# A change to a kernel

A Trainium2 kernel in Tile. Each change is traced through the code before it is run; then its result is given, and at the end why.

## The inputs

From the reference program:

~~~python
D_MODEL = 1024
BATCH = 1
SEQ = 512
DEPTH = 1
HEAD_DIM = 64
N_ATTN_HEADS = 8
ATTN_WIDTH = N_ATTN_HEADS * HEAD_DIM
DILATED_BRANCHES = ((128, 1), (512, 4), (2048, 16))
N_SSD_HEADS = 4
SSD_HEAD_DIM = 64
SSD_WIDTH = N_SSD_HEADS * SSD_HEAD_DIM
SSD_GROUPS = 2
SSD_STATE = 128
CONV_WIDTH = 4
SSD_CHUNK = 128
CONV_CH = SSD_WIDTH + 2 * SSD_GROUPS * SSD_STATE
N_MEM_HEADS = 4
MEM_WIDTH = N_MEM_HEADS * HEAD_DIM
N_MEM = 256
MIX_WIDTH = ATTN_WIDTH + SSD_WIDTH + MEM_WIDTH
N_IN_COLS = 3 * ATTN_WIDTH + SSD_WIDTH + CONV_CH + N_SSD_HEADS + MEM_WIDTH
N_BUCKETS = 32
MAX_DISTANCE = 2048
N_EXPERTS = 16
N_EXPERT_GROUPS = 4
EXPERTS_PER_GROUP = N_EXPERTS // N_EXPERT_GROUPS
TOP_K = 2
D_EXPERT = 1024
ALPHA = (2 * DEPTH) ** 0.25
BETA = (8 * DEPTH) ** -0.25
LN_EPS = 1e-5
RMS_EPS = 1e-5
kernel_name = 'hybrid_dilated_ssd_memory_moe'
~~~

The reference program's inputs, by name, type and shape:

~~~text
x: float32 [1, 512, 1024]
mem: float32 [1, 256, 1024]
w_in: float32 [1, 1024, 2820]
w_out: float32 [1, 1024, 1024]
rel_bias: float32 [32, 8]
conv_w: float32 [1, 4, 768]
conv_b: float32 [1, 768]
dt_bias: float32 [1, 4]
a_log: float32 [1, 4]
d_skip: float32 [1, 4]
ssd_norm_w: float32 [1, 256]
w_mem_kv: float32 [1, 1024, 512]
mem_bias: float32 [1, 4, 256]
ln1_g: float32 [1, 1024]
ln1_b: float32 [1, 1024]
ln2_g: float32 [1, 1024]
ln2_b: float32 [1, 1024]
w_router: float32 [1024, 16]
b_router: float32 [16]
w_gate: float32 [1, 16, 1024, 1024]
w_up: float32 [1, 16, 1024, 1024]
w_down: float32 [1, 16, 1024, 1024]
~~~

## The kernel

This version passes the check below. Parts that the changes do not touch are left out, as marked.

~~~python
import math
from contextlib import ExitStack, nullcontext
import concourse.bass as bass
import concourse.tile as tile
from concourse import mybir
from concourse.masks import make_identity
from concourse._compat import with_exitstack
F32 = mybir.dt.float32
F32R = mybir.dt.float32r
BF16 = mybir.dt.bfloat16
I32 = mybir.dt.int32
U32 = mybir.dt.uint32
AF = mybir.ActivationFunctionType
OP = mybir.AluOpType
AX = mybir.AxisListType
# ... lines 16 to 23 left out
        self.rows, self.groups, self.slots = rows, groups, rows * groups
        self.tiles = 128 // rows
# ... lines 26 to 29 left out
HEAVY, LIGHT = Kind(32, 3), Kind(64, 1)
# ... lines 31 to 37 left out
class Plan:
# ... lines 39 to 41 left out
    def add(self, eng, cost, emit, deps=(), use=(), prio=0.0, lag=0.12, wait=0.0):
        self.ops.append((eng, cost, emit, [d for d in deps if d is not None], use, prio, lag, wait))
        return len(self.ops) - 1
    def run(self):
# ... lines 46 to 52 left out
        while pending:
            best = None
            for i in pending:
                eng, cost, emit, deps, use, prio, lag, wait = self.ops[i]
# ... lines 57 to 67 left out
            eng, cost, emit, deps, use, prio, lag, _ = self.ops[i]
# ... lines 69 to 80 left out
def kernel_body(ctx, tc, x, mem, w_in, w_out, rel_bias, conv_w, conv_b, dt_bias, a_log, d_skip,
# ... lines 82 to 84 left out
    V, S, G, T = nc.vector, nc.scalar, nc.gpsimd, nc.tensor
# ... lines 86 to 89 left out
    NR, NR2, NR3, NR4, NQ = 8, 4, 3, 4, 6
    cst = ctx.enter_context(tc.tile_pool(name="cst", bufs=1))
    raws = ctx.enter_context(tc.tile_pool(name="raws", bufs=NR))
    his = ctx.enter_context(tc.tile_pool(name="his", bufs=4))
    los = ctx.enter_context(tc.tile_pool(name="los", bufs=4))
    rawm = ctx.enter_context(tc.tile_pool(name="rawm", bufs=NR2))
# ... lines 96 to 98 left out
    dram = ctx.enter_context(tc.tile_pool(name="dram", bufs=1, space=DRAM))
    banks = [pp]
    def bank(tag):
        if banks[0] is None:
            return mis("ps_g")
        return pp.tile([128, 512], F32, name=tag, tag=tag)
# ... lines 105 to 110 left out
    def bcast(ap_row, n, name, pool=cst, tag=None):
        t = pool.tile([128, n], F32, name=name, tag=tag or name)[:, :n]
        nc.gpsimd.dma_start(t, bass.AP(tensor=ap_row.tensor, offset=ap_row.offset, ap=[[0, 128], [1, n]]))
        return t
# ... lines 115 to 118 left out
    i16 = cst.tile([128, 16], F32)
    G.iota(i16, pattern=[[1, 16]], base=0, channel_multiplier=0, allow_small_or_imprecise_dtypes=True)
# ... lines 121 to 135 left out
    oneb = cst.tile([128, 128], BF16)
    G.memset(oneb, 1.0)
    NJ = -(-512 // HEAVY.slots)
    tie = cst.tile([128, 16], F32)
    G.iota(tie, pattern=[[-1, 16]], base=15, channel_multiplier=0, allow_small_or_imprecise_dtypes=True)
# ... lines 141 to 153 left out
        r = raws.tile([128, 1040], F32, name="raw")
# ... lines 155 to 182 left out
    xbuf = dram.tile([512, 1024], F32)
    es1 = ExitStack()
    esk = ExitStack()
    mixt = [rawm.tile([128, 1024], F32, name="raw").rearrange("p (a n) -> p a n", a=2) for _ in range(4)]
# ... lines 187 to 228 left out
        T.matmul(p, ah, bh, start=first, stop=False, skip_group_check=True)
        T.matmul(p, ah, bl, start=False, stop=False, skip_group_check=True)
        T.matmul(p, al, bh, start=False, stop=last, skip_group_check=True)
# ... lines 232 to 240 left out
    blks = [raws.tile([128, 1040], F32, name="raw") for _ in range(2)]
# ... lines 242 to 261 left out
    add = plan.add
    came, got = [], {}
# ... lines 264 to 266 left out
    def moved(key, tag, n, what, prio, cost=0.107):
        src, hi, lo, dst, deps = what
        def tr(i):
# ... lines 270 to 285 left out
        got[key] = [None, None]
# ... lines 287 to 290 left out
        b = add("DVE", 0.05 + n * 0.00106, lambda: V.tensor_sub(part(1, los, "lo"), v, got[key][0].bitcast(F32)), [a],
                [("hl", key)], prio, 0.2)
        return [a, b]
    def mem_kv(k, cost):
        w, kk = (k, 0) if k < 2 else (k // 2 + 1, k % 2)
        def mm(i, b):
            h, l = got["w", w]
            c = slice(b * 128, (b + 1) * 128)
            o = a2[i][:, b * 256:(b + 1) * 256]
            if i == 0:
                mm3(o, h[:, kk, c], l[:, kk, c], mh[:, k, :], ml[:, k, :], k == 0 and b == 0, k == 7)
            else:
                mm3(o, mh[:, k, c], ml[:, k, c], h[:, kk, 256:], l[:, kk, 256:], k == 0 and b == 0, k == 7)
# ... lines 304 to 375 left out
        def f(b, p):
            t = xbc[:, j, :]
            S.activation(t, p, AF.Identity, bias=cb[:, j:j + 1], scale=cw[:, 3, j:j + 1])
            for w in range(3):
                d = 3 - w
                V.scalar_tensor_tensor(t[:, d:], p[:, :512 - d], cw[:, w, j:j + 1], t[:, d:], op0=OP.mult, op1=OP.add)
# ... lines 382 to 402 left out
        nc.gpsimd.dma_start(mb, bass.AP(tensor=mem_bias.tensor, offset=mem_bias[0, h].offset, ap=[[0, 128], [1, 256]]))
# ... lines 404 to 429 left out
        r = raws.tile([128, 1040], F32, name="raw").rearrange("p (k f) -> p k f", k=4)
# ... lines 431 to 454 left out
    pw1 = es2.enter_context(tc.tile_pool(name="pw1", bufs=1, reuse_waits="tile"))
# ... lines 456 to 488 left out
    V.tensor_tensor(nx, nx, flat, op=OP.max)
    S.activation(u, nx, AF.Exp, scale=-1.0)
    V.tensor_scalar(zz, u, 2.0, None, op0=OP.add)
# ... lines 492 to 497 left out
    V.scalar_tensor_tensor(pl, pl, 1.0, zz, op0=OP.add, op1=OP.mult)
    V.tensor_scalar(dt, flat, 0.0, None, op0=OP.max)
    V.scalar_tensor_tensor(dt, pl, 2.0, dt, op0=OP.mult, op1=OP.add)
# ... lines 501 to 506 left out
    pc = bank('sc')
    T.matmul(pc[:, 0:16], tri, adf, start=True, stop=True)
    T.matmul(pc[:, 16:32], ones, adf, start=True, stop=True)
    cs = pw1.tile([128, 32], F32)
# ... lines 511 to 521 left out
    for c in range(4):
# ... lines 523 to 547 left out
        py = bank('av')
# ... lines 549 to 581 left out
        V.scalar_tensor_tensor(yy, yy, r, nrw, op0=OP.mult, op1=OP.mult)
        po = bank('tr')
# ... lines 584 to 604 left out
    at = es3.enter_context(tc.tile_pool(name="at", bufs=2, reuse_waits="tile"))
# ... lines 606 to 608 left out
    add, got = plan.add, {}
    def load(key, src, shape, prio):
        return add("SP", 0.1, lambda: got.__setitem__(("raw", key), stage(src, shape)), (), [("raw", key)], prio, 3.0)
    def parts_of(key, src, shape, prio, deps=(), pool=False, loaded=False):
# ... lines 613 to 620 left out
        return a, add(*(("Pool", 2.3) if pool else ("DVE", 1.11)), lambda: (G if pool else V).tensor_sub(part(los, "lo", F32R), got["raw", key], got["hi", key].bitcast(F32)),
                      [a], [("raw", key), ("hi", key), ("lo", key)], prio)
    def proj(key, c0, prio, deps=()):
# ... lines 624 to 626 left out
        def mm(k):
            if k == 0:
                got["pj", key] = bank("pj")
            mm3(got["pj", key], got["hi", key][:, k], got["lo", key][:, k], xh[:, k, :], xl[:, k, :], k == 0, k == 7)
# ... lines 631 to 634 left out
        if (tag, key) not in got:
# ... lines 636 to 638 left out
        key = f"q{hp}"
# ... lines 640 to 645 left out
            b = add("DVE", 0.6, lambda z=z: V.scalar_tensor_tensor(
                A()[own(1 - z), z], p()[own(z)], 0.125, A()[own(z), z].bitcast(F32), op0=OP.mult, op1=OP.subtract),
                [a], [("pj", key), ("A", hp)], prio)
            QK.setdefault((hp, z), []).extend([a, b])
    def keys(hp, prio):
        key = f"k{hp}"
# ... lines 652 to 657 left out
            b = add("DVE", 0.6, lambda z=z: V.tensor_sub(Lk()[own(z)], p()[own(z)], B()[own(z), z].bitcast(F32)), [a],
                    [("pj", key), ("B", hp), ("Lk", hp)], prio)
            c = add("Pool", 1.9, lambda z=z: G.tensor_copy(B()[own(1 - z), z], B()[own(z), z].bitcast(F32)), [a], [("B", hp)], prio)
# ... lines 661 to 663 left out
    def head(h, p1, p2):
# ... lines 665 to 692 left out
            g = add("DVE", 0.06, lambda key=key: V.tensor_scalar(got["mx", key], got["mx", key], -1.0, None, op0=OP.mult), [m],
                    [M], p1)
# ... lines 695 to 701 left out
        for i in range(4):
# ... lines 703 to 717 left out
            def high(key=key, i=i, n=n):
                got["h", key] = at.tile([128, n], F32R, name=f"pa_h{i}")
                S.activation(got["h", key], got["tr", key][:, :n], AF.Copy)
            def low(key=key, i=i, n=n):
                got["l", key] = at.tile([128, n], F32R, name=f"pa_l{i}")
                V.tensor_sub(got["l", key], got["tr", key][:, :n], got["h", key].bitcast(F32))
            def value(key=key, i=i):
                if i == 0:
                    got["av", h] = bank("av")
                weighted(pv(), slice(i * 128, 512), VV[:, i], h, got["h", key], got["l", key], i == 0, False)
            H_, L_ = (f"h{i}", h), (f"l{i}", h)
            a = add("ACT", 0.1 + n / 1280, high, [t], [("tr", key), H_], p2)
            b = add("DVE", 0.07 + n / 960, low, [a], [("tr", key), H_, L_], p2)
            w = add("PE", 2 * n / 2400, value, [b, start], [av, H_, L_], p2)
            if i == 0:
                start = w
            ends.append(w)
# ... lines 735 to 738 left out
        folded[h] = add("DVE", 0.6, lambda: V.tensor_add(mixT[hp][own(z)], pv()[own(z)], got["pv", h][own(z)]), [f],
                        [av, ("pv", h)], p2)
# ... lines 741 to 743 left out
    def mix(k, prio, deps, pool=False):
        a = add("ACT", 0.55, lambda: S.activation(mixh[:, k, :], mixT[k], AF.Copy), deps, (), prio)
        mixed[k] = add(*(("Pool", 1.2) if pool else ("DVE", 0.6)), lambda: (G if pool else V).tensor_sub(mixl[:, k, :], mixT[k], mixh[:, k, :].bitcast(F32)), [a], (), prio)
    wo, begun, third, loads = {}, {}, {}, {}
    def project(a, b, wo, ks):
        c = slice(b * 128, (b + 1) * 128)
# ... lines 750 to 771 left out
    for b in range(4):
        d = [proj_last if b < 2 else scored]
        for k in (4, 5, 6, 7, 0, 1, 2):
            key = f"wo{k // 2}"
            def fill(b=b, k=k, key=key):
                if k == 4:
                    begun[b] = bank("pj" if b < 2 else "sc")
                wo[k // 2] = got["hi", key], got["lo", key]
                project(begun[b], b, wo, [k])
            d = [add("PE", 0.64, fill, [*d, halves_of[k // 2][1], mixed[k]],
                     [("hi", key), ("lo", key), ("pj" if b < 2 else "sc", f"o{b}")], 100.0 + 10.0 * k + b)]
        third[b] = add("PE", 0.64, lambda b=b: project(begun[b], b, wo, [3]), [*d, halves_of[1][1], mixed[3]],
                       [("hi", "wo1"), ("lo", "wo1"), ("pj" if b < 2 else "sc", f"o{b}")], 90.0)
    second = {k2: parts_of(f"wp{k2}", None, (2, 512), 97.0, (), loaded=True) for k2 in (2, 3, 0)}
    with tc.manual_schedule(engines=MAN | {mybir.EngineType.PE, mybir.EngineType.Pool}):
# ... lines 787 to 789 left out
    px = ctx.enter_context(tc.tile_pool(name="px", bufs=1, side="right", reuse_waits="tile"))
    c1 = px.tile([128, 4, 1024], BF16)
    c2 = px.tile([128, 4, 1024], BF16)
    c3 = px.tile([128, 4, 1024], BF16)
    P = px.tile([128, 4, 2 * HEAVY.groups * 128], BF16)
    G.memset(P, 0.0)
    pos1 = px.tile([128, 4, 2], F32)
    base = px.tile([128, 4, 16], F32)
    lims = px.tile([128, 4, 16], F32)
# ... lines 799 to 801 left out
    meta = px.tile([128, 4, 16, 5], BF16)
    sel = px.tile([128, 4, 16], BF16)
    first = px.tile([128, 4, 16], F32)
    gs = px.tile([128, 4, 2], F32)
    for i in range(2):
        G.tensor_copy(meta[:, :, :, i], tokc[:, i])
    pxt = ctx.enter_context(tc.tile_pool(name="pxt", bufs=1, side="right", reuse_waits="tile"))
    es5 = ExitStack()
    po = es5.enter_context(tc.tile_pool(name="po", bufs=1, side="right", reuse_waits="tile"))
    pr1 = es5.enter_context(tc.tile_pool(name="pr1", bufs=1, side="right", reuse_waits="tile"))
# ... lines 812 to 833 stand in the diff
        r = res[b][:, n * 512:(n + 1) * 512]
        V.scalar_tensor_tensor(r, r, ALPHA, p, op0=OP.mult, op1=OP.add)
    def moments(b, n):
        V.bn_stats(stats[:, b, n, :], res[b][:, n * 512:(n + 1) * 512])
    def chain(eng, prio, deps, steps, use=()):
        d = list(deps)
        for cost, step in steps:
            d = [add(eng, cost, step, d, use, prio)]
        return d[0]
    def logit(b, n, prio, deps):
        key = ("lg", b, n)
        r = res[b][:, n * 512:(n + 1) * 512]
        def turn():
            got[key] = bank("tr")
# ... lines 848 to 852 left out
        def product():
            for k in range(4):
                T.matmul(lg[:, b * 16:(b + 1) * 16], got["rT", key][:, k, :], wg[:, 4 * n + k, :], start=not lgs,
                         stop=n == 1 and k == 3, skip_group_check=True)
                lgs.append(k)
        t = add("PE", 0.43, turn, deps, [("tr", key)], prio)
        c = add("ACT", 0.5, copy, [t], [("tr", key), ("rT", key)], prio)
        return t, add("PE", 0.86, product, [c], [("rT", key)], prio)
    lgs, summed, scaled = [], {}, {}
    def half(b, n, deps, prio, mprio, lprio, use):
        r = add("DVE", 0.65, lambda: residual(b, n, got["o", b, n]), deps, use, prio)
        m = add("DVE", 0.62, lambda: moments(b, n), [r], (), mprio)
        return m, logit(b, n, lprio, [r])
    def lane(b, deps, prio):
        d = deps
        def mm(k):
            if k == 4:
                got["o", b, 1] = bank("pj")
            project(got["o", b, 1], b, wo2, [k])
        for k in (4, 5, 6, 7, 0, 1, 2, 3):
            key = f"wp{k // 2}"
            d = [add("PE", 0.64, lambda k=k: mm(k), [*d, second[k // 2][1]], [("hi", key), ("lo", key), ("pj", f"l{b}")],
# ... lines 875 to 885 left out
        def shift():
            V.tensor_scalar(v()[:, 1:2].bitcast(I32), v()[:, 0:1].bitcast(I32), 1, None, op0=OP.logical_shift_right)
            V.tensor_scalar(v()[:, 3:4], v()[:, 0:1], 0.5, None, op0=OP.mult)
        steps = [(0.1, open_), (0.12, eps), (0.12, shift),
                 (0.06, lambda: V.tensor_scalar(v()[:, 2:3].bitcast(I32), v()[:, 1:2].bitcast(I32), -1.0,
# ... lines 891 to 895 left out
        steps.append((0.06, lambda: V.tensor_mul(q()[:, 3:4], q()[:, 2:3], v()[:, 2:3])))
        r = chain("DVE", 130.0 + b, [m, summed[b]], steps, [Q, W])
        t0, l0 = logits[b]
        s = chain("DVE", 130.0 + b, [r, l, l0], [
# ... lines 900 to 903 left out
    def bulk(b, q, v, deps, Q, W):
        ends, t = [], {}
        for n in range(2):
            c = slice(n * 512, (n + 1) * 512)
            r = res[b][:, c]
            pr, key, use = 300.0 + 10 * b + n, ("left", b, n), [("left", (b, n))]
            def low(c=c, r=r, key=key):
                got[key] = p2.tile([128, 512], F32, name="left")
                V.tensor_sub(got[key], r, c1[:, b, c])
            a = add("ACT", 0.7, lambda r=r: S.activation(r, r, AF.Identity, bias=q()[:, 3:4], scale=v()[:, 2:3]), deps, [Q, W], 200.0 + b)
            normed[b, n] = a
            h = add("ACT", 0.55, lambda c=c, r=r: S.activation(c1[:, b, c], r, AF.Copy), [a], (), pr)
            lw = add("DVE", 0.6, low, [h], use, pr, 0.12, 0.3)
            m = add("ACT", 0.55, lambda c=c, key=key: S.activation(c2[:, b, c], got[key], AF.Copy), [lw], use, pr)
            add("DVE", 0.6, lambda c=c, key=key: V.tensor_sub(c3[:, b, c], got[key], c2[:, b, c]), [m], use, pr, 0.12, 0.3)
# ... lines 919 to 926 stand in the diff
        s, t = sc[:, bs], {}
        s2 = s.rearrange("p a (g b) -> p a g b", b=2)
        pair = lambda x: x.rearrange("p a (g b) -> p a g b", b=2)
        ia = i16[:, None, :].to_broadcast([128, n, 16])
        def new():
            for name, z in (("sq", 4), ("t8a", 8), ("t8b", 8), ("t4a", 4), ("t4b", 4), ("ms", 16)):
                t[name] = tl(name, z)
            t["i8"] = p2.tile([128, n, 8], U32, name="i8")
            V.tensor_reduce(t["sq"][:, :, 0], s, axis=AX.X, op=OP.max)
        q = lambda i: t["sq"][:, :, i:i + 1]
        d = chain("DVE", prio, deps, [(0.1, new), (0.1, lambda: V.tensor_sub(s, s, q(0).to_broadcast([128, n, 16])))])
# ... lines 938 to 945 left out
        def group():
            for z in range(n):
                V.scalar_tensor_tensor(t["t4a"][:, z], t["t4b"][:, z], t["sq"][:, z, 1:2], k4t, op0=OP.is_equal, op1=OP.mult)
        def members():
            for z in range(n):
                V.scalar_tensor_tensor(t["ms"][:, z], k16[:, z], t["sq"][:, z, 2:3], s[:, z], op0=OP.is_equal, op1=OP.mult)
# ... lines 952 to 957 left out
        d = chain("DVE", prio, [d], [
            (0.15, first2), (0.15, then2),
            (0.07, lambda: V.tensor_tensor(t["t4b"], t["t4b"], t["t4a"], op=OP.max)),
            (0.08, lambda: V.tensor_reduce(t["sq"][:, :, 1], t["t4b"], axis=AX.X, op=OP.max)),
            (0.15, group),
            (0.08, lambda: V.tensor_reduce(t["sq"][:, :, 2], t["t4a"], axis=AX.X, op=OP.max)),
            (0.2, members),
            (0.15, best), (0.15, where),
            (0.07, lambda: V.tensor_copy(t["sq"][:, :, 0:2], t["i8"][:, :, 0:2])),
            (0.1, lambda: V.tensor_tensor(first[:, bs], ia, q(0).to_broadcast([128, n, 16]), op=OP.is_equal)),
            (0.1, lambda: V.tensor_tensor(sel[:, bs], ia, q(1).to_broadcast([128, n, 16]), op=OP.is_equal)),
            (0.1, lambda: V.tensor_tensor(sel[:, bs], sel[:, bs], first[:, bs], op=OP.add))])
        def count():
            for b in range(b0, b0 + n):
                T.matmul(pp1[:, b * 16:(b + 1) * 16], trib, sel[:, b, :], start=b == 0, stop=True, skip_group_check=True)
                if b < 3:
                    T.matmul(pp1[:, 64 + b * 16:80 + b * 16], oneb, sel[:, b, :], start=False, stop=True, skip_group_check=True)
        E = slice(0, 2)
        before = []
        if b0 == 0:
            before = [(0.1, lambda: V.tensor_mul(lims[:, bs, E], lims[:, bs, E], sel[:, bs, E]))]
        elif b0 == 3:
            before = [(0.1, lambda: V.tensor_mul(lims[:, 3, E], lims[:, 3, E], sel[:, 3, E]))]
        w = chain("DVE", prio, [d], before) if before else None
        c = add("PE", 0.12 + 0.03 * n, count, [d, *list(selected.values())[-1:]], (), mprio)
# ... lines 983 to 986 left out
        elif b0 == 2:
            steps = [(0.1, step) for step in reach2(pp1, E)] + [(0.1, lambda: V.tensor_mul(lims[:, 2, E], lims[:, 2, E], sel[:, 2, E]))]
        d = chain("DVE", prio, [c, w], steps + [(0.1, step) for step in found(pp1, bs, E, pos1)])
        def put(b):
            g = slice(*in_reach(HEAVY, b))
            pat = HEAVY.view((fwd if b < 2 else rev)[HEAVY])[:, 0, g, 0]
            for z in range(2):
                V.tensor_scalar(P32[:, b, z, g], pat, pos1[:, b, z:z + 1], None, op0=OP.is_equal)
        for b in range(b0, b0 + n):
            put_at[b] = add("DVE", 0.5, lambda b=b: put(b), [d], (), prio)
        if b0 == 2:
            chain("DVE", prio + 0.5, [d], [(0.1, lambda: reach3(pp1, E))])
# ... lines 999 to 1015 left out
    selected, put_at, normed, left_to, used = {}, {}, {}, {}, {}
    def before(kinds, z):
        return sum(k.groups * 128 for k in kinds[:z]), sum(k.slots for k in kinds[:z])
    def place(b, pos, kinds, z, reach=None, row=True):
        kind, n = kinds[z], before(kinds, z)[0]
        g = [0, kind.groups]
        if reach and kind is HEAVY:
            g = [0, reach // 32] if b < 2 else [3 - reach // 32, 3]
        pat = (fwd if b < 2 or not row else rev)[kind]
# ... lines 1025 to 1032 stand in the diff
        if pool == "quarter":
            return quarters[n % NQ]
        if pool is his or pool is los:
            return pool.tile([128, 1040], F32, name="hi" if pool is his else "lo")[:, :1024]
        return (loopw if pool == "loopw" else pool).tile([128, 1040 if pool is raws else 1024], F32, name="raw")[:, :1024]
    def block(w, e, k, cols=slice(0, 1024)):
        if isinstance(e, int):
            return w[0, e][k * 128:(k + 1) * 128, cols]
        return w[0].rearrange("e d f -> (e d) f")[bass.ds(e * 1024 + k * 128, 128), cols]
    def wload(w, k, rows=None):
        r = slot(rows is not None)
        if rows is None:
            nc.sync.dma_start(r, block(*w, k))
        else:
            nc.gpsimd.indirect_dma_start(out=r, out_offset=None, in_=w,
                                         in_offset=bass.IndirectOffsetOnAxis(ap=rows[:, k:k + 1], axis=0))
# ... lines 1049 to 1053 left out
    def picked(kinds, o, b, whole=False):
        parts = [(0, kinds)] if len(set(kinds)) == 1 else [(z, kinds[z:z + 1]) for z in range(len(kinds))]
        for z, ks in parts:
# ... lines 1057 to 1060 left out
            if kind is HEAVY:
                r = slice(0, 3) if whole else slice(*in_reach(kind, b))
                yield oz.rearrange("p (e g s) -> p e g s", e=ne, g=3)[:, :, r], i[:, :, r, 0]
            else:
                r = slice(*in_reach(kind, b))
                yield oz.rearrange("p (e s) -> p e s", e=ne)[:, :, r], i[:, :, 0, 0, r]
    def gather(kinds, whole=False):
        n = before(kinds, len(kinds))[1]
        p = [bank("pj").rearrange("p (k n) -> p k n", k=2) for i in range(4)]
        for k in range(8):
            fresh = k % 2 == 0
            for b in range(4):
                for src in (c1, c2, c3):
                    for o, i in picked(kinds, p[k // 2][:, k % 2], b, whole):
                        T.matmul(o, src[:, b, k * 128:(k + 1) * 128], i, start=fresh, stop=b == 3 and src is c3,
                                 skip_group_check=True)
# ... lines 1077 to 1080 left out
    def scaled_x(src, k, n):
        if k % 2 == 0:
            S.activation(X[:, k, :n], src, AF.Identity, bias=bT[:, k:k + 1], scale=gT[:, k:k + 1])
        else:
            V.tensor_scalar(X[:, k, :n], src, gT[:, k:k + 1], bT[:, k:k + 1], op0=OP.mult, op1=OP.add)
    def targets(kinds, row):
        p = bank("pj")
        of = [z for z, kind in enumerate(kinds) for _ in range(kind.groups)]
        m = len(of)
        v = P[:, :, :m * 128].rearrange("p b (m r) -> p b m r", m=m)
        for i in range(m):
            for b in range(4):
                T.matmul(p[:, 8 * i:8 * i + 5], v[:, b, i], row(b, of[i]), start=b == 0 and i == 0, stop=b == 3,
                         skip_group_check=True)
        t = pxt.tile([128, 6, 6], F32, name="it", bufs=4)[:, :m]
        idx = pxt.tile([128, 6], I32, name="idx", bufs=4)
        gt = pxt.tile([128, 6], F32, name="gt", bufs=4)
        V.tensor_copy(t[:, :, :5], p[:, :8 * m].rearrange("p (e c) -> p e c", e=m)[:, :, :5])
        V.tensor_scalar(t[:, :, 5], t[:, :, 1], 0.0, 100000.0, op0=OP.is_equal, op1=OP.mult)
        V.tensor_add(t[:, :, 0], t[:, :, 0], t[:, :, 1])
        for kind in dict.fromkeys(kinds):
            c = [i for i in range(m) if kinds[of[i]] is kind]
            c = slice(c[0], c[-1] + 1)
            V.tensor_scalar(t[:, c, 0], t[:, c, 0], float(kind.tiles), chunk_of[kind], op0=OP.mult, op1=OP.add)
        V.tensor_tensor(idx[:, :m], t[:, :, 5], t[:, :, 0], op=OP.add)
        V.tensor_reduce(gt[:, :m], t[:, :, 2:5], axis=AX.X, op=OP.add)
# ... lines 1107 to 1110 left out
    add("X", 0.0, lambda: wo2.__setitem__(1, (got["hi", "wp1"], got["lo", "wp1"])), [second[1][1]])
# ... lines 1112 to 1119 left out
    def gather_early():
        banks_, tags = {}, ("pj", "pj", "sc", "sc")
        nonlocal X
        def mm(b, i):
            first = i not in banks_
            if first:
                banks_[i] = bank(tags[i]).rearrange("p (k n) -> p k n", k=2)
            g = slice(*in_reach(HEAVY, b))
            for k in (2 * i, 2 * i + 1):
                o = banks_[i][:, k % 2, :2 * HEAVY.slots].rearrange("p (e g s) -> p e g s", e=2, g=3)[:, :, g]
                T.matmul(o, res[b][:, k * 128:(k + 1) * 128], P32[:, b, :, g], start=first and k == 2 * i, stop=b == 3,
                         skip_group_check=True)
        def scaled_(i, k):
            nonlocal X, room
            if room is None:
                room = late.tile([128, 4096], F32, name="X", tag="a")
                X = room[:, :8 * 2 * HEAVY.slots].rearrange("p (k n) -> p k n", k=8)
            scaled_x(banks_[i][:, k % 2, :2 * HEAVY.slots], k, 2 * HEAVY.slots)
# ... lines 1138 to 1144 stand in the diff
    X = room = None
    gather_early()
    for b in range(4):
        ends = left_to[b] + used[b]
        for eng, cost, step in residue(b):
# ... lines 1150 to 1155 stand in the diff
        lambda: V.reciprocal(gr_, gr_),
        lambda: V.tensor_mul(gs, top[:, :, 0:2], gr_[:, :, None].to_broadcast([128, 4, 2])))])
    with tc.manual_schedule(engines=MAN | {mybir.EngineType.PE, mybir.EngineType.Pool}):
        plan.run()
    quarters_ = late.tile([128, 4, 1024], F32, name="quarters", tag="b")
    quarters = [quarters_[:, i] for i in range(4)] + [room[:, 2048:3072], room[:, 3072:]]
    es5.close()
# ... lines 1163 to 1168 left out
    def mis(name):
        return pm.tile([128, 512], F32, name=name, tag="mis")
    loopw = ctx.enter_context(tc.tile_pool(name="loopw", bufs=NR3, reuse_waits="tile"))
    pe = ctx.enter_context(tc.tile_pool(name="pe", bufs=2, reuse_waits="tile"))
    pf = ctx.enter_context(tc.tile_pool(name="pf", bufs=1, reuse_waits="tile"))
    def gemm(kind, w, rows, L, a, wait=None):
        for k in range(8):
            r = wload(w, k, rows)
            for g in range(kind.groups):
                for t in range(kind.tiles):
                    T.matmul(out_of(kind, a, t, g), L(k, g), r[:, t * kind.chunk:(t + 1) * kind.chunk],
                             start=k == 0 and g * kind.chunk % 512 == 0, stop=k == 7, tile_position=(0, t * kind.rows),
                             skip_group_check=True)
# ... lines 1182 to 1184 left out
    def sums(kind, n=2):
        width = kind.groups * kind.chunk
        return [(slice(c, min(c + 512, width)), acc()) for c in range(0, width, 512)]
    def of_x(kind, x):
        return lambda k, g: X[:, k, x + g * kind.rows:x + (g + 1) * kind.rows]
# ... lines 1190 to 1205 left out
    def turn(kind, hh, H=None):
# ... lines 1207 to 1209 left out
        for q in range(0, n, 4):
            m = min(4, n - q)
            p = mis("ps_h")
# ... lines 1213 to 1222 left out
    def to_rows(kind, y, idx):
        for g in range(kind.groups):
            nc.gpsimd.indirect_dma_start(
                out=xbuf.rearrange("t (n c) -> (t n) c", n=kind.tiles), out_offset=bass.IndirectOffsetOnAxis(ap=idx[:, g:g + 1], axis=0),
                in_=y[:, g * kind.chunk:(g + 1) * kind.chunk], in_offset=None, bounds_check=512 * kind.tiles - 1,
                oob_is_err=False, compute_op=OP.add)
    def down(kind, wd, rows, H, idx, gt):
# ... lines 1230 to 1233 left out
        for g in range(kind.groups):
            c = slice(g * kind.chunk, (g + 1) * kind.chunk)
# ... lines 1236 to 1238 left out
            else:
                S.activation(y[:, c], src, AF.Copy, scale=gt[:, g:g + 1])
        to_rows(kind, y, idx)
    def rest():
        n_more = nc.values_load(nlefti[0:1, 0:1], min_val=0, max_val=16 * NJ)
        with tc.If(n_more > 0):
            with tc.For_i(0, n_more, 1):
                room, used = pxt.tile([128, 512], F32, name="xt"), [0]
# ... lines 1247 to 1253 left out
                def count(pattern, base, step):
                    t = part(*[n for _, n in pattern])
                    G.iota(t, pattern=pattern, base=base, channel_multiplier=step, allow_small_or_imprecise_dtypes=True)
                    return t
                wt = count([[-16, NJ], [-1, 16]], 16 * NJ, 0)
                eid = count([[0, NJ], [1, 16]], 0, 0)
# ... lines 1260 to 1263 left out
                V.tensor_mul(big, rem, wt)
                V.tensor_reduce(pick[:, 0:1], big.rearrange(rf), axis=AX.X, op=OP.max)
                V.tensor_scalar(big, wt, pick[:, 0:1], None, op0=OP.is_equal)
                V.tensor_sub(rem, rem, big)
# ... lines 1268 to 1272 left out
                V.tensor_scalar(oh, eid[:, 0, :], pick[:, 1:2], None, op0=OP.is_equal)
# ... lines 1274 to 1277 left out
                ohb = oh[:, None, :].to_broadcast([128, 4, 16])
                V.tensor_mul(t4, pos2, ohb)
                V.tensor_reduce(posx, t4, axis=AX.X, op=OP.add)
                V.tensor_scalar(posx, posx, pick[:, 2:3], None, op0=OP.subtract)
                for i in range(5):
                    V.tensor_mul(t4, meta[:, :, :, i], ohb)
                    V.tensor_reduce(r4[:, :, i], t4, axis=AX.X, op=OP.add)
                V.tensor_copy(row1, r4)
                rowf = pe.tile([128, 8], F32, name="rowf", bufs=1)
                num = part(16)
                V.scalar_tensor_tensor(num, oh, 1.0, numf, op0=OP.mult, op1=OP.mult, accum_out=pick[:, 4:5])
# ... lines 1289 to 1291 left out
                rows = pe.tile([128, 8], I32, name="rows", bufs=1)
                V.tensor_copy(rows, rowf)
                for b in range(4):
                    place(b, posx[:, b:b + 1], (HEAVY,), 0, row=False)
                gather((HEAVY,), whole=True)
                idx, gt = targets((HEAVY,), lambda b, e: row1[:, b, :])
                wrows = [w[0].rearrange("e d f -> (e d) f") for w in (w_gate, w_up, w_down)]
                hh = gate(HEAVY, wrows[0], rows, 0)
                gated(hh, up(HEAVY, wrows[1], rows, 0))
                down(HEAVY, wrows[2], rows, turn(HEAVY, hh, X[:, :, HEAVY.slots:]), idx, gt)
# ... lines 1302 to 1320 stand in the diff
        red(rk[:, 0], t)
        V.tensor_tensor(t, sel, rb, op=OP.mult)
        red(rk[:, 1], t)
        V.tensor_sub(rk[:, 1], rk[:, 1], rk[:, 0])
        to = lambda i, x: x[:, :, None].to_broadcast([128, 4, 16])
        V.tensor_tensor(gp, ib, to(0, rk[:, 0]), op=OP.is_equal)
        V.tensor_tensor(t, ib, to(1, rk[:, 1]), op=OP.is_equal)
        selp = pf.tile([128, 4, 16], BF16, name="selp")
        V.tensor_tensor(selp, gp, t, op=OP.add)
        V.tensor_tensor(gp, gp, gs[:, :, 0:1].to_broadcast([128, 4, 16]), op=OP.mult)
        V.tensor_tensor(t, t, gs[:, :, 1:2].to_broadcast([128, 4, 16]), op=OP.mult)
# ... lines 1332 to 1336 left out
        pw = mis("ps_c")
        for b in range(4):
            T.matmul(pw[:, b * 16:(b + 1) * 16], trib, selp[:, b, :], start=b == 0, stop=True, skip_group_check=True)
            if b < 3:
                T.matmul(pw[:, 64 + b * 16:80 + b * 16], oneb, selp[:, b, :], start=False, stop=True, skip_group_check=True)
        E = slice(0, 16)
# ... lines 1343 to 1348 left out
        V.tensor_tensor(lims, lims, selp, op=OP.mult)
        for step in found(pw, slice(0, 4), E, posx):
            step()
        over = pf.tile([128, 4, 16], BF16, name="over")
        V.tensor_tensor(over, selp, lims, op=OP.subtract)
        pcnt = mis("ps_c")
        for b in range(5):
            for i in range(min(b + 1, 4)):
                T.matmul(pcnt[:, b * 16:(b + 1) * 16], trib if i == b else oneb, over[:, i, :], start=b == 0, stop=i in (b, 3),
                         skip_group_check=True)
        pos2 = wide("pos2", 4, 16)
        V.scalar_tensor_tensor(pos2, pcnt[:, :64].rearrange("p (b e) -> p b e", b=4), 1.0, over, op0=OP.add, op1=OP.mult)
        rem = wide("rem", NJ, 16)
        V.tensor_tensor(rem, pcnt[:, None, 64:80].to_broadcast([128, NJ, 16]), lim, op=OP.is_gt)
        nleft = wide("nleft", 1)
# ... lines 1364 to 1370 stand in the diff
    def kind_of(j):
        return HEAVY if j < N_HEAVY else LIGHT
    def pair_of(i):
        return tuple(kind_of(j) for j in PROG[i // 2 * 2:i // 2 * 2 + 2])
    for i, j in enumerate(PROG):
        z, kinds = i % 2, pair_of(i)
        kind, x = kinds[z], before(kinds, z)[1]
# ... lines 1378 to 1384 stand in the diff
            H = prev[0]()
        au = up(kind, (w_up, e), None, x)
        if i == 15:
            break
        gated(hh, au)
        if prev is not None:
            prev[1](H)
        c = before(kinds, z)[0] // 128
        to = kind, e, idx[:, c:c + kind.groups], gt[:, c:c + kind.groups]
        prev = lambda hh=hh, kind=kind: turn(kind, hh), lambda H, to=to: down(to[0], (w_down, to[1]), None, H, *to[2:])
        if z == 0 and i < 14:
            for b in range(4):
                for y in range(2):
                    j2 = PROG[i + 2 + y]
                    place(b, posx[:, b, j2:j2 + 1], pair_of(i + 2), y)
        elif i < 14:
# ... lines 1401 to 1407 stand in the diff
            T.matmul(p[e_ * 64:(e_ + 1) * 64, b * 128:(b + 1) * 128], P[:, b, e_ * 192:e_ * 192 + 64], identb, start=b == 0, stop=True,
                     tile_position=(0, e_ * 64), skip_group_check=True)
    S.activation(PT, p, AF.Copy)
    gate2 = pf.tile([128, 1], F32)
    for e_ in range(2):
        V.tensor_copy(gate2[e_ * 64:(e_ + 1) * 64], gt[e_ * 64:(e_ + 1) * 64, e_:e_ + 1])
    wd = [[slot() for _ in range(2)] for _ in range(8)]
    CH = [slice(0, 512), slice(512, 1024)]
    q = pf.tile([128, 8, 4], F32)
    g2b, b2b, H15_, y_, *rr = [slot() for _ in range(8)]
    for c in CH:
        for k in range(8):
            for r, w in zip(wd[k], (e14, e15)):
                nc.sync.dma_start(r[:, c], block(w_down, w, k, c))
    for t, src in ((g2b, ln2_g[0]), (b2b, ln2_b[0])):
        nc.sync.dma_start(t, bass.AP(tensor=src.tensor, offset=src.offset, ap=[[0, 128], [1, 1024]]))
    rest()
    H15 = H15_[:, :512].rearrange("p (k s) -> p k s", k=8)
    yh, yl = [pe.tile([128, 1024], F32R, name=name, bufs=1) for name in ("yh", "yl")]
    su = pf.tile([128, 2, 4], F32)
    sq = pf.tile([128, 2, 4], F32)
    junk = y_[:, :512]
    zz = {}
    plan = Plan(dict(acc=2, mis=4))
    add, got = plan.add, {}
    plan.free.update(SP=0.0, PE=0.0, ACT=0.0, DVE=0.0)
    def comes(dst, src, bytes_, deps=()):
        return add("SP", bytes_ / 400e3, lambda: nc.sync.dma_start(dst, src), deps, (), 0.1 * len(plan.ops), 1.2)
    rr_in = {}
    for n in range(2):
        for b in range(4):
            rr_in[n, b] = comes(rr[b][:, CH[n]], xbuf[b * 128:(b + 1) * 128, CH[n]], 262144)
    def turned_():
        p = got["ps_h"] = mis("ps_h")
        for k in range(4):
            T.transpose(p[:, k * 128:(k + 1) * 128], hh[:, k * 128:(k + 1) * 128], ident)
    g15 = add("DVE", 0.66, lambda: V.tensor_mul(hh[:, c15], hh[:, c15], a15), (), (), 1.0)
    t15 = add("PE", 0.43, turned_, [g15], [("mis", "h")], 3.0, 0.2)
    h15 = add("ACT", 0.6, lambda: S.activation(H15, got["ps_h"].rearrange("p (k s) -> p k s", k=8), AF.Copy), [t15], [("mis", "h")], 3.0, 0.2)
    def step(k, n):
        if k == 0:
            got["p", n] = acc()
        for e_, H_ in ((0, H14), (1, H15)):
            T.matmul(got["p", n][e_ * 64:(e_ + 1) * 64], of_h(LIGHT, H_)(k, 0), wd[k][e_][:, CH[n]], start=k == 0, stop=k == 7,
                     tile_position=(0, e_ * 64), skip_group_check=True)
    def part(n, which):
        c = CH[n]
        if which == 0:
            S.activation(yh[:, c], got["p", n], AF.Copy, scale=gate2)
        else:
            V.scalar_tensor_tensor(yl[:, c], got["p", n], gate2, yh[:, c].bitcast(F32), op0=OP.mult, op1=OP.subtract)
    def spread(n, b):
        p = got["ps_y", n, b] = mis("ps_y")
        for y in (yh, yl):
            T.matmul(p, PT[:, b * 128:(b + 1) * 128], y[:, CH[n]], start=y is yh, stop=y is yl)
    def sums_(n, b):
        r = rr[b][:, CH[n]]
        V.scalar_tensor_tensor(r, got["ps_y", n, b], 1.0, r, op0=OP.mult, op1=OP.add, accum_out=su[:, n, b:b + 1])
    def square(b, n):
        S.activation(junk, rr[b][:, CH[n]], AF.Square, bias=q[:, 0, b:b + 1], accum_out=sq[:, n, b:b + 1])
    def mean(b):
        V.tensor_scalar(q[:, 1, b:b + 1], su[:, 0, b:b + 1], su[:, 1, b:b + 1], -1.0 / 1024.0, op0=OP.add, op1=OP.mult)
    def root(c, step):
# ... lines 1471 to 1475 left out
        elif step == 2:
            V.tensor_scalar(var, sq[:, 0, c], -0.5 / 1024.0, -0.5 * LN_EPS, op0=OP.mult, op1=OP.add)
        elif step == 3:
            V.tensor_add(var, var, d)
        elif step == 4:
            V.scalar_tensor_tensor(var, sq[:, 1, c], -0.5 / 1024.0, var, op0=OP.mult, op1=OP.add)
        elif step == 5:
            S.activation(s, var, AF.Sqrt, scale=-2.0)
# ... lines 1484 to 1491 left out
    def centre(b, n):
        if b not in zz:
            zz[b] = raws.tile([128, 1040], F32, name="z", tag="raw")[:, :1024]
        V.scalar_tensor_tensor(zz[b][:, CH[n]], rr[b][:, CH[n]], q[:, 1, b:b + 1], g2b[:, CH[n]], op0=OP.add, op1=OP.mult)
    def norm(b, n):
        r = rr[b][:, CH[n]]
# ... lines 1498 to 1500 left out
    for n in range(2):
        d = [h15]
        for k in range(8):
            d = [add("PE", 0.86, lambda k=k, n=n: step(k, n), d, [("acc", f"p{n}")], 6.0 + 4 * n, 0.2)]
# ... lines 1505 to 1508 left out
        for b in range(4):
            s_ = add("PE", 0.46, lambda n=n, b=b: spread(n, b), [l], [("mis", f"y{n}{b}")], 11.0 + 0.1 * n + 0.01 * b, 0.2)
            done[n, b] = add("DVE", 0.74, lambda n=n, b=b: sums_(n, b), [s_, rr_in[n, b]], [("mis", f"y{n}{b}")], 12.0 + n + 0.01 * b, 0.07)
            if n == 0:
                about[b] = add("DVE", 0.07, lambda b=b: V.tensor_scalar(q[:, 0, b:b + 1], su[:, 0, b:b + 1], -1.0 / 512.0, None, op0=OP.mult),
                               [done[n, b]], (), 11.0, 0.2)
# ... lines 1515 to 1517 left out
    for c in (slice(0, 1), slice(1, 2), slice(2, 4)):
# ... lines 1519 to 1534 left out
def kernel(**inputs):
# ... lines 1536 to 1542 left out
    for name in _INS:
        a = _np.ascontiguousarray(inputs[name])
        arrays[f"in_{name}_dram"] = a
        args.append(nc.dram_tensor(f"in_{name}_dram", a.shape, _mybir.dt.from_np(a.dtype), kind="ExternalInput").ap())
    for i, (shape, dtype) in enumerate(_OUTS):
        dt = _mybir.dt.from_np(_np.dtype(dtype))
        args.append(nc.dram_tensor(f"out_{i}_dram", shape, dt, kind="ExternalOutput").ap())
# ... lines 1550 to 1552 left out
    got = tuple(r.results[0][f"out_{i}_dram"] for i in range(len(_OUTS)))
    return got[0]
~~~

## The check

Each version is built for the chip and then run in the instruction-level simulator with its race detector on. The run must end, and the outputs must be finite and agree with the reference within bounds. A version can fail by a data race, a semaphore race, a deadlock, NaN or inf, wrong values, a read of memory that it has not written, or a refusal by the build. The simulator fills memory that was never written with NaN and refuses most reads of bytes that still belong to an earlier tile. Tile gives a tile its slot at its first write; tiles of one tag take their slots in the order in which the code first writes them, while other ready work may be reordered; a deadlock over slots is found when the kernel is built.

## Change 1, to the kernel above

~~~diff
--- before.py
+++ after.py
@@ -812,22 +812,18 @@
     p2 = es5.enter_context(tc.tile_pool(name="p2", bufs=2, side="right", reuse_waits="tile"))
     pr0 = es5.enter_context(tc.tile_pool(name="pr0", bufs=1, side="right", reuse_waits="tile"))
     g1b = bcast(ln1_g[0], 1024, "g1b", po)
+    b1b = bcast(ln1_b[0], 1024, "b1b", po)
     raw2 = ctx.enter_context(tc.tile_pool(name="raw2", bufs=NR4, reuse_waits="tile"))
-    b1b = raw2.tile([128, 1024], F32, name="raw")
-    nc.sync.dma_start(b1b, bass.AP(tensor=ln1_b[0].tensor, offset=ln1_b[0].offset, ap=[[0, 128], [1, 1024]]))
     res = [(po, po, pr1, pr0)[3 - b].tile([128, 1024], F32, name=f"res{b}") for b in (3, 2, 1, 0)][::-1]
     res_in = {}
     for b in range(4):
         res_in[b] = add("SP", 0.1, lambda b=b: nc.sync.dma_start(res[b], x[b * 128:(b + 1) * 128, :]), (), (), 0.0, 3.0 + 1.5 * b)
     scale = [add("DVE", 0.6, lambda t=t: V.tensor_scalar(t, t, ALPHA, None, op0=OP.mult), [res_in[3]], (), 145.0, 3.0) for t in (b1b, g1b)]
-    def biased():
-        for b in range(4):
-            nc.sync.dma_start(xbuf[b * 128:(b + 1) * 128, :], b1b)
-    add("SP", 0.1, biased, scale[:1])
     lg = bank('av')
     pp1 = bank('av')
     stats = po.tile([128, 4, 2, 6], F32)
     top = po.tile([128, 4, 8], F32)
+    sc32 = po.tile([128, 256], F32, name="sc32")
     P32 = po.tile([128, 4, 2, HEAVY.groups, HEAVY.rows], F32)
     sc = po.tile([128, 4, 16], F32)
     def residual(b, n, p):
@@ -919,8 +915,10 @@
             ends.append(lw)
         left_to[b] = ends + scale
     def residue(b):
-        return [*[("DVE", 0.66, lambda c=c: V.tensor_mul(res[b][:, c], res[b][:, c], g1b[:, c])) for c in (slice(0, 512), slice(512, 1024))],
-                ("Pool", 1.0, lambda: nc.gpsimd.dma_start(xbuf[b * 128:(b + 1) * 128, :], res[b], accum_op=OP.add))]
+        cs = (slice(0, 512), slice(512, 1024))
+        return [*[("DVE", 0.61, lambda f=f, g=g, c=c: f(res[b][:, c], res[b][:, c], g[:, c]))
+                  for f, g in ((V.tensor_mul, g1b), (V.tensor_add, b1b)) for c in cs],
+                ("ACT", 0.1, lambda: nc.scalar.dma_start(xbuf[b * 128:(b + 1) * 128, :], res[b]))]
     def select(b0, n, prio, deps, mprio):
         bs = slice(b0, b0 + n)
         tl = lambda name, *shape: p2.tile([128, n, *shape], F32, name=name)
@@ -1025,8 +1023,7 @@
         return V.tensor_scalar(P[:, b, n + g[0] * 128:n + g[1] * 128], pat[:, g[0] * 128:g[1] * 128], pos, None,
                                op0=OP.is_equal)
     cnt = [0]
-    cycle = NR * [raws] + NR2 * [rawm] + NR4 * [raw2] + NQ * ["quarter"] + 4 * [his] + 4 * [los] + NR3 * ["loopw"]
-    turns = 24 * cycle
+    turns = NR * [raws] + 24 * (NR2 * [rawm] + NR4 * [raw2] + NQ * ["quarter"] + 4 * [his] + 4 * [los] + NR * [raws] + NR3 * ["loopw"])
     def slot(loop=False):
         pool = "loopw" if loop else turns[cnt[0]]
         n, cnt[0] = turns[:cnt[0]].count(pool), cnt[0] + (not loop)
@@ -1138,7 +1135,7 @@
         for i in range(4):
             d, use = [], [(tags[i], f"g{i}")]
             for b in range(4):
-                d = [add("PE", 0.45, lambda b=b, i=i: mm(b, i), [*d, put_at[b], normed[b, i // 2]], use, 140.0 + i)]
+                d = [add("PE", 0.45, lambda b=b, i=i: mm(b, i), [*d, put_at[b], normed[b, i // 2]], use, 270.0 + i)]
                 used.setdefault(b, []).extend(d)
             for k in (2 * i, 2 * i + 1):
                 add("DVE" if k % 2 else "ACT", 0.45, lambda i=i, k=k: scaled_(i, k), d + dl, use, 280.0 + i)
@@ -1150,6 +1147,24 @@
             ends = [add(eng, cost, step, ends, (), 405.0 + 10 * b, 0.12, 0.3)]
     for b in range(4):
         add("DVE", 0.5, lambda b=b: [place(b, pos1[:, b, z:z + 1], (HEAVY, HEAVY), z, REACH[b]) for z in range(2)], [put_at[b]], (), 402.0)
+    key, rank, numf = [px.tile([128, 16], F32, name=name) for name in ("key", "rank", "numf")]
+    num = px.tile([128, 16], I32)
+    sq16 = sc32.rearrange("p (a b) -> p a b", a=16)
+    def totals():
+        got["tot"] = bank("tr")
+        for b in range(4):
+            T.matmul(got["tot"][:, 0:16], oneb, sel[:, b, :], start=b == 0, stop=b == 3, skip_group_check=True)
+    q16 = lambda x, i: x[:, :, None].to_broadcast([128, 16, 16]) if i else x[:, None, :].to_broadcast([128, 16, 16])
+    tot = add("PE", 0.2, totals, list(put_at.values()), [("tr", "tot")], 320.0)
+    tot = add("DVE", 0.17, lambda: V.scalar_tensor_tensor(key, got["tot"][:, 0:16], 16.0, tie, op0=OP.mult, op1=OP.add), [tot],
+              [("tr", "tot")], 299.0)
+    chain("DVE", 299.0, [tot], [
+        (0.4, lambda: V.tensor_tensor(sq16, q16(key, 0), q16(key, 1), op=OP.is_gt)),
+        (0.4, lambda: V.tensor_reduce(rank, sq16, axis=AX.X, op=OP.add)),
+        (0.4, lambda: V.tensor_tensor(sq16, q16(rank, 0), q16(i16, 1), op=OP.is_equal)),
+        (0.4, lambda: V.tensor_tensor(sq16, sq16, q16(i16, 0), op=OP.mult)),
+        (0.4, lambda: V.tensor_reduce(numf, sq16, axis=AX.X, op=OP.add)),
+        (0.2, lambda: V.tensor_copy(num, numf))])
     gr_ = po.tile([128, 4], F32)
     chain("DVE", 400.0, list(put_at.values()), [(0.13, step) for step in (
         lambda: V.tensor_add(gr_, top[:, :, 0], top[:, :, 1]),
@@ -1302,19 +1317,6 @@
     def sort():
         wide = lambda name, *shape: pf.tile([128, *shape], F32, name=name)
         red = lambda o, i: V.tensor_reduce(o, i, axis=AX.X, op=OP.add)
-        pc = mis("ps_c")
-        for b in range(4):
-            T.matmul(pc[:, 0:16], oneb, sel[:, b, :], start=b == 0, stop=b == 3, skip_group_check=True)
-        key, rank, numf = wide("key", 16), wide("rank", 16), wide("numf", 16)
-        sq = pxt.tile([128, 512], F32, name="xt")[:, :256].rearrange("p (a b) -> p a b", a=16)
-        V.scalar_tensor_tensor(key, pc[:, 0:16], 16.0, tie, op0=OP.mult, op1=OP.add)
-        V.tensor_tensor(sq, key[:, None, :].to_broadcast([128, 16, 16]), key[:, :, None].to_broadcast([128, 16, 16]), op=OP.is_gt)
-        red(rank, sq)
-        V.tensor_tensor(sq, rank[:, None, :].to_broadcast([128, 16, 16]), i16[:, :, None].to_broadcast([128, 16, 16]), op=OP.is_equal)
-        V.tensor_tensor(sq, sq, i16[:, None, :].to_broadcast([128, 16, 16]), op=OP.mult)
-        red(numf, sq)
-        num = pf.tile([128, 16], I32, name="num")
-        V.tensor_copy(num, numf)
         rb, ib = rank[:, None, :].to_broadcast([128, 4, 16]), i16[:, None, :].to_broadcast([128, 4, 16])
         t, rk, gp = wide("t416", 4, 16), wide("rk", 2, 4), wide("gp", 4, 16)
         V.tensor_tensor(t, first, rb, op=OP.mult)
@@ -1364,7 +1366,7 @@
         V.tensor_reduce(nleft, rem.rearrange("p j e -> p (j e)"), axis=AX.X, op=OP.add)
         nlefti = pf.tile([128, 1], I32, name="nlefti")
         V.tensor_copy(nlefti, nleft)
-        return num, numf, pos2, rem, nlefti
+        return pos2, rem, nlefti
     posx = pf.tile([128, 4, 16], F32)
     def number(j, engines):
         return j if j < FIX else nc.values_load(num[0:1, j:j + 1], engines=engines, min_val=0, max_val=15)
@@ -1378,7 +1380,7 @@
         e = number(j, [mybir.EngineType.SP])
         hh = gate(kind, (w_gate, e), None, x)
         if i == 0:
-            num, numf, pos2, rem, nlefti = sort()
+            pos2, rem, nlefti = sort()
         if z == 0:
             idx, gt = targets(kinds, lambda b, e: meta[:, b, PROG[i + e], :])
         if prev is not None:
@@ -1401,7 +1403,7 @@
             gather(pair_of(i + 1))
     e14, e15 = to[1], e
     H14, (c15, a15) = H, au[0]
-    PT = px.tile([128, 512], F32R)
+    PT = slot()[:, :512].bitcast(F32R)
     p = mis("ps_pt")
     for b in range(4):
         for e_ in range(2):
~~~

### Trace

1. The hunks, in order.
 - `b1b` moves from `raw2` (SP DMA) to `po` through `bcast` (Pool DMA). `biased`, the four writes of `b1b` into `xbuf`, goes. `sc32`, 1 KiB, is new in `po`.
 - `residue` becomes two multiplies, two adds and a plain ACT-queue store to `xbuf`, in place of an accumulating Pool DMA.
 - `turns`, the rotation of weight slots, becomes 8 `raws`, then 24 cycles that end in `raws` and `loopw`.
 - The priority of `mm` in `gather_early` goes from 140 to 270.
 - Expert totals and ranks move from `sort` into the plan: `key`, `rank`, `numf`, `num` in `px`, one "tr" bank.
 - `sort` loses that block and returns three values.
 - `PT` moves from `px` to `slot()[:, :512].bitcast(F32R)`.

2. Residual arithmetic. Before, `xbuf` got ALPHA·b1 and then `res*g1b` was added. Now `V.tensor_mul(..., g1b)` and `V.tensor_add(..., b1b)` run over columns 0:512 and 512:1024, then the store. Both `b1b` and `g1b` are still multiplied by ALPHA in `scale`, and `left_to[b] = ends + scale` puts both scalings before the first step. The loop `for f, g ... for c in cs` gives mul, mul, add, add. Each step is chained on the last through `ends = [add(...)]`, and `f`, `g`, `c` are bound as defaults. The value is the same.

3. Does losing the initial fill of `xbuf` leave bytes unwritten? Four stores of `xbuf[b * 128:(b + 1) * 128, :]` for b = 0..3 cover rows 0 to 511, all 1024 columns. The store is fp32 to fp32, without accumulate, which ACT may issue; the Trainium skill ties accumulate and cast to GpSimd only. Later accumulates through `to_rows` touch the same tracked DRAM tile, so Tile supplies the completion wait between the two queues. Closed.

4. `mm` at priority 270. It still depends on `put_at[b]` and `normed[b, i // 2]`, and `used[b]` holds back the in-place multiply of `res[b]`. Only the choice among ready operations changes.

5. The moved ranking. `q16(x, 0)` broadcasts over the middle axis and `q16(x, 1)` over the last. `is_gt` on `q16(key, 0), q16(key, 1)` therefore compares key[b] > key[a], as the old `key[:, None, :]` against `key[:, :, None]` did. The next two tensor steps map the same way. `totals` reads all four `sel` blocks after `put_at`, each of which follows its `select`. The bank is claimed as `("tr", "tot")` by both writer and reader, and the vector step has one PSUM input. `num`, `numf` and `rank` are written in the plan, before `number`, `sort` and `rest` read them; `px` lives in `ctx`, so `es5.close()` does not end them. `sq16` is finished with inside the plan. Closed.

6. Where does the rotation stand at the tail? One cycle now has 4 + 4 + 6 + 4 + 4 + 8 + 3 = 33 places: `rawm` 0–3, `raw2` 4–7, quarter 8–13, `his` 14–17, `los` 18–21, `raws` 22–29, `loopw` 30–32. Eight `raws` precede the first cycle.
 Trips: at i = 0, gate and up take 8 + 8 slots. A middle i takes gate 8, up 8, and a down of 8 for the previous expert. At i = 15, gate and up run and `break` comes before `prev[1](H)`. So there are 16 × 16 = 256 slots for gate and up, and 14 × 8 = 112 for the downs of experts 0 to 13: 368 in all, on the printed callers. The bodies of `gate` and `up` are partly left out.
 `PT` is then slot 368: 368 − 8 = 360 = 10 × 33 + 30, the first `loopw` place. `wd[0][0]` and `wd[0][1]` take 31 and 32, also `loopw`. The other 14 `wd` tiles take 0–13. `g2b, b2b, H15_, y_` and the four `rr` take 14–21.

7. Is holding all of `loopw` harmful? `loopw` has `bufs=NR3`, that is 3, under tag "raw". `rest()` reaches `wload(w, k, rows)` with rows, and `r = slot(rows is not None)` then always takes `loopw`. So the gathered weight loads in `rest` ask for a slot that `PT`, `wd[0][0]` and `wd[0][1]` occupy.
 First writes: `S.activation(PT, p, AF.Copy)` and `nc.sync.dma_start(r[:, c], block(w_down, w, k, c))` both stand in the code before `rest()`, so the three slots are taken first.
 Last reads: `wd[k][e_][:, CH[n]]` in `step`, and `PT[:, b * 128:(b + 1) * 128]` in `spread`. Both are in the plan built after `rest()`.

8. Could those reads be scheduled ahead of the loop and free the slots? `step` opens with `got["p", n] = acc()`, and `turned_` and `spread` open with `mis(...)`. `rest` turns its own expert through `turn`, which calls `mis("ps_h")`, a tile of tag "mis", before the final plan writes its own. Tiles of one tag are first written in code order, so `spread`, the reader of `PT`, cannot write its "mis" tile before those inside `rest`. Those of `turn` come after the gate loads, which wait for `loopw`. `rest` is one `tc.If` unit and nothing outside interleaves with it. Even if `wd[0]` were read early, only two slots of three would come free; each load in `rest` rotates on, and the third reaches `PT`'s slot. The cycle is: load in `rest` → release of `PT` → `spread` → "mis" order → `rest`.
 The `If` may be skipped at run time, but the slot allocation is done at build time, so a zero `n_more` does not help.

9. Does the old rotation contradict this count? There the cycle began with 8 `raws` and `loopw` sat at 30–32. Slot 368 = 11 × 33 + 5, and the 24 tail tiles took places 5 to 28, clear of `loopw`. That agrees with a passing kernel. If hidden callers shifted the count by −5 to +1, the old tail still avoided `loopw`; over that same range the new 25 places, starting at 25 to 31, always include some `loopw` place. The finding does not rest on the exact 368.

10. Remaining: `po` grows by 5 KiB per partition, and the total cannot be formed from the printed lines. `PT` as an fp32r view is written by ACT as fp32r, and its 512 columns fit the slot. `zz` takes four `raws`, which the tail no longer holds, so it adds no cycle.

11. Ranking: the arithmetic, the `xbuf` order and the early ranking close. The certain fault is `PT` and two `wd` tiles filling the three `loopw` slots across `rest()`, whose own loads need them. The forecast is a deadlock over slots, found while the kernel is built.

Verdict before the run: it deadlocks (chance of passing: 8 in 100).

### Result

The version deadlocked.

~~~text
DeadlockException: Deadlock detected!
Tile raw_9098 (needed by I-8913, BassTileConditionalBlock from kernel.py::1259) is waiting for a slot of tag 'raw' (without tag= or offset=, a tile's tag is its name) of pool 'loopw' (bufs=3); all of that tag's slots are held by raw_8832, raw_8846, raw_8847.
If the tiles on a line above must be live at the same time, raise bufs= for their tag or give some of them another tag.
  line 1552, in kernel: with _tile.TileContext(nc) as tc:
~~~

## Trying a fix

Steps 6 to 8 found it: holders raw_8832, raw_8846 and raw_8847 fit `PT`, `wd[0][0]` and `wd[0][1]`, filling `loopw` (bufs=3); raw_9098 is the load in the conditional block of `rest`. The tail must skip `loopw`, whatever the count; the expert rotation can stay.

~~~diff
--- before.py
+++ after.py
@@ -1404,4 +1404,5 @@
     e14, e15 = to[1], e
     H14, (c15, a15) = H, au[0]
+    turns[cnt[0]:] = [pool for pool in turns[cnt[0]:] if pool != "loopw"]
     PT = slot()[:, :512].bitcast(F32R)
     p = mis("ps_pt")
~~~

From slot 368 the 25 tail tiles now take `rawm`, `raw2`, the quarters, `his`, `los` and three `raws`, so `rest` finds all of `loopw` free. Earlier entries, and so the quarter count, stay unchanged. Five `raws` remain for the four `zz`. No space is added. A race or wrong value hidden behind the failed build, in the moved ranking or the `PT` view, is the remaining risk. Chance of passing: 85 in 100.

The patched version passed the check.

The run confirms that the tail no longer blocks `rest`; the ranking and `PT` view now pass too, though not on a chip. It does not confirm slot 368 or "Five `raws` remain", which rest on the left-out `gate` and `up` and on left-out lines of `down`. The patch cures the fault for the check, keeps the experts' rotation and gives up the tail's `loopw` turns.

## Why change 1 failed

A tile keeps its slot until its last access. When such tiles hold all of a tag's slots across a block, and their readers stand behind that block and cannot be scheduled ahead of it, a request inside it cannot be met; the message states the held slots. Before the change, `PT` had its own tile in `px`, and, by step 9's count, the cycle put the tail's other tiles on places clear of `loopw`.

On a chip. The build stops while the instructions are being ordered, so no program exists and nothing reaches a chip.

The trace in hindsight. Step 7 decided it: three tail tiles hold `loopw` across `rest()`. The result confirms the holder count, the pool and the conditional block. Step 6's 368 rests on `gate` and `up`, whose bodies are left out whole, not partly as step 6 says, and on left-out lines of `down`; the patched version does not depend on that count to keep the tail off `loopw`.

Step 9's shift of −5 to +1 moves the start from place 30 to 25 through 31, and some `loopw` place is indeed always included; holding all three needs a start of 30 or earlier. At +1 only two are held.

Step 8 is unsupported in "the third reaches `PT`'s slot": slots are given from a pool of free ones, and the message reports that all three are held. Step 8's "mis" ordering argument is not shown by the message.

To carry over. When a change shifts a shared slot rotation or adds a taker to it, recount which pool each long-lived tail tile lands in, and check that together these tiles leave enough slots in each pool that a block before their last reads must allocate from.
